# A change to a kernel

A Trainium2 kernel in raw Bass. Each change is traced through the code before it is run; then its result is given, and at the end why.

## The inputs

From the reference program:

~~~python
D_MODEL = 1024
BATCH = 1
SEQ = 256
DEPTH = 1
RWKV_HEADS = 8
RWKV_HEAD_DIM = 64
RWKV_WIDTH = RWKV_HEADS * RWKV_HEAD_DIM
DECAY_LORA = 64
AAA_LORA = 64
MV_LORA = 32
GATE_LORA = 128
LN_X_EPS = 64e-5
MOBA_HEADS = 8
MOBA_HEAD_DIM = 64
MOBA_WIDTH = MOBA_HEADS * MOBA_HEAD_DIM
MOBA_BLOCK = 256
MOBA_TOPK = 3
Q_CHUNK = 128
REL_BUCKETS = 32
REL_MAX_DIST = 128
N_GROUPS = 4
EXPERTS_PER_GROUP = 8
N_EXPERTS = N_GROUPS * EXPERTS_PER_GROUP
FINE_TOPK = 2
D_EXPERT = 512
MOE_CHUNK = 1024
NORM_EPS = 1e-6
QK_EPS = 1e-6
IN_WIDTH = 3 * RWKV_WIDTH + 3 * MOBA_WIDTH + 2 * D_MODEL
SPLITS = [RWKV_WIDTH, 2 * RWKV_WIDTH, 3 * RWKV_WIDTH,
          3 * RWKV_WIDTH + MOBA_WIDTH, 3 * RWKV_WIDTH + 2 * MOBA_WIDTH,
          3 * RWKV_WIDTH + 3 * MOBA_WIDTH, 3 * RWKV_WIDTH + 3 * MOBA_WIDTH + D_MODEL]
kernel_name = 'hybrid_rwkv7_moba_hmoe'
~~~

The reference program's inputs, by name, type and shape:

~~~text
x: float32 [1, 256, 1024]
norm_mix_g: float32 [1, 1024]
norm_ffn_g: float32 [1, 1024]
w_in: float32 [1, 1024, 5120]
mu_rkv: float32 [1, 3, 512]
mu_x: float32 [1, 3, 1024]
w0: float32 [1, 512]
w1: float32 [1, 1024, 64]
w2: float32 [1, 64, 512]
a0: float32 [1, 512]
a1: float32 [1, 1024, 64]
a2: float32 [1, 64, 512]
g1: float32 [1, 1024, 128]
g2: float32 [1, 128, 512]
k_k: float32 [1, 512]
k_a: float32 [1, 512]
r_k: float32 [1, 8, 64]
lnx_g: float32 [1, 512]
lnx_b: float32 [1, 512]
vres_mu: float32 [0, 1024]
vres_v0: float32 [0, 512]
vres_v1: float32 [0, 1024, 32]
vres_v2: float32 [0, 32, 512]
q_gain: float32 [1, 64]
k_gain: float32 [1, 64]
rel_bias: float32 [32, 8]
w_br_rwkv: float32 [1, 512, 1024]
w_br_moba: float32 [1, 512, 1024]
w_out: float32 [1, 1024, 1024]
w_grp: float32 [1, 1024, 4]
b_grp: float32 [1, 4]
w_exp: float32 [1, 1024, 32]
b_exp: float32 [1, 32]
w_gate: float32 [1, 32, 1024, 512]
w_up: float32 [1, 32, 1024, 512]
w_down: float32 [1, 32, 512, 1024]
~~~

## The kernel

This version passes the check below. Parts that the changes do not touch are left out, as marked.

~~~python
from contextlib import ExitStack
import concourse.bass as bass
from concourse import mybir
F32 = mybir.dt.float32
F32R = mybir.dt.float32r
I32 = mybir.dt.int32
U32 = mybir.dt.uint32
ALU = mybir.AluOpType
ACT = mybir.ActivationFunctionType
AX = mybir.AxisListType
P = 128
T, D = 256, 1024
TT, KD = T // P, D // P
CW = 512
CT = CW // P
H, HD = 8, 64
NG, EG = 4, 8
NE = NG * EG
FE = 512
S = 64
NC = T // S
MAXO = 2 * T // (S + 1)
# ... lines 23 to 32 left out
C_ID, C_BO, C_MK, C_TRI, C_ONE = 0, 128, 256, 256 + 7 * 128, 256 + 8 * 128
C_DESC = C_ONE + 128
C_EB = C_DESC + NG + NE
C_IP = C_EB + NE
C_UE = C_IP + 8
C_UB = C_UE + 3 * NE
C_M0T = C_UB + 3 * NE
C_EPS = C_M0T + P
NCONST = C_EPS + 2
V_GMIX, V_MRKV, V_MX, V_W0, V_A0, V_KK, V_KA, V_RK, V_LG, V_LB, V_QG, V_KG = 0, 8, 20, 44, 48, 52, 56, 60, 64, 68, 72, 73
NVEC = 74
def bcast(ap, axis, n):
    dims = [list(d) for d in ap.ap]
    dims.insert(axis, [0, n])
    return bass.AP(ap.tensor, ap.offset, dims)
def build(nc, x, norm_mix_g, norm_ffn_g, w_in, mu_rkv, mu_x, w0, w1, w2, a0, a1, a2, g1, g2, k_k, k_a, r_k,
          lnx_g, lnx_b, q_gain, k_gain, rel_bias, w_br_rwkv, w_br_moba, w_out, w_grp, b_grp, w_exp, b_exp,
          w_gate, w_up, w_down, consts, bias_consts, slot_rows, out):
    with ExitStack() as ctx:
# ... lines 52 to 58 left out
        banks = [ctx.enter_context(nc.psum_tensor(f"bank{i}", [P, 512], F32)) for i in range(8)]
        sem_names = (
            "consts vecs lora_w lora2 biasc xin xre "
            "rms0 rms1 xsn vecT PT xT xnT xsplit musplit "
            "hi lo_d lo_p half projev "
            "prefill prefset vecmm vec vecst hank lora lt sgm loraout gout "
            "sq ssum qkv qks qkn vtT vtok score nmx prob pnorm pT pTc av avc "
# ... lines 66 to 74 stand in the diff
        slot_in = [ctx.enter_context(nc.semaphore(f"s_slot{i}")) for i in range(NS)]
        bias_rows = nc.dram_tensor("bias_rows", [H, 384], F32).ap()
        xn2_dram = nc.dram_tensor("xn2_rows", [T, D], F32).ap()
        lists = nc.dram_tensor("slot_lists", [NE * T, 4], F32).ap()
        y_dram = nc.dram_tensor("expert_rows", [2 * T, D], F32).ap()
        def R(off, *dims, p0=0, p1=P):
            n = 1
            for d in dims:
                n *= d
            v = reg[p0:p1, off:off + n]
            if len(dims) == 2:
                return v.rearrange("p (a b) -> p a b", a=dims[0])
            if len(dims) == 3:
                return v.rearrange("p (a b c) -> p a b c", a=dims[0], b=dims[1])
            if len(dims) == 4:
                return v.rearrange("p (a b c d) -> p a b c d", a=dims[0], b=dims[1], c=dims[2])
            return v
# ... lines 92 to 105 left out
        cst = R(0, NCONST)
        ident, bones, tri, ones = (cst[:, o:o + P] for o in (C_ID, C_BO, C_TRI, C_ONE))
        masks = cst[:, C_MK:C_MK + 7 * P].rearrange("p (l n) -> p l n", l=7)
        VT = R(NCONST, NVEC)
        SM = NCONST + NVEC
        st_ = R(SM, 16)
# ... lines 112 to 119 left out
        over = R(SM + 80, 20)
        rowv = R(SM + 100, 2, 2, 4)
        addr = R(SM + 116, 2, 2)
        assert SM + 120 <= 2000
        eps, lnx_eps = (cst[:, C_EPS + i:C_EPS + i + 1] for i in range(2))
        O_XNT, O_AR, O_B, O_K, O_V, O_G, O_YR, O_YM = 2000, 4056, 6104, 7128, 8152, 9176, 10200, 11224
        xnT = R(O_XNT, KD, T + 1)
        xin = R(O_AR, TT, D)
        xrs = R(O_V, TT, D)
        AR = R(O_AR, CT, 2, 2, P)
        Bc = R(O_B, CT, T)
# ... lines 131 to 157 left out
        vtm = R(O_YR, TT, CW)
        xh, xl = (xs[:, i * 2048:(i + 1) * 2048].rearrange("p (k t) -> p k t", k=KD) for i in range(2))
        ysp = xs[:, :].rearrange("p (b q c t) -> p b q c t", b=2, q=2, c=CT)
# ... lines 161 to 166 stand in the diff
        ysb = [R(O_B + 1024 * b, 2, 512, p1=S) for b in range(2)]
        ty = R(O_YR, 512, p1=S)
        ub = R(O_YR + 512, 512, p1=S)
# ... lines 170 to 175 stand in the diff
            k = 8 if kind in ("cols", "rows") else 4
            return ring[:, slot, :].rearrange("p (k n) -> p k n", k=k)
# ... lines 178 to 187 left out
        def split_hi(eng, g, b, slot, kind, j, landed):
            landed()
            if not isinstance(g, int) or g >= NB:
                eng.wait_ge(s["half"], g - NB + 1)
            eng.activation(part_view(wh, b, kind), half_view(slot, kind, j), ACT.Copy).then_inc(s["hi"], 1)
        def split_lo(eng, g, b, slot, kind, j, which):
            k = 8 if kind == "cols" else 4
            q = slice(0, 3 * k // 4) if which == "lo_d" else slice(3 * k // 4, k)
            eng.wait_ge(s["hi"], g + 1)
            eng.tensor_tensor(part_view(wl, b, kind)[:, q, :], half_view(slot, kind, j)[:, q, :],
                              part_view(wh, b, kind)[:, q, :].bitcast(F32), ALU.subtract).then_inc(s[which], 1)
# ... lines 199 to 224 left out
        def first_hi(eng, i):
            c, j, kind, o = FIRST[i]
            split_hi(eng, 2 * PRE + o, (2 * PRE + o) % NB, c, kind, j, lambda: eng.wait_ge(slot_in[c], 16))
        def first_lo(eng, i, which):
            c, j, kind, o = FIRST[i]
            split_lo(eng, 2 * PRE + o, (2 * PRE + o) % NB, c, kind, j, which)
# ... lines 231 to 260 left out
        def _(sp):
# ... lines 262 to 268 left out
            def pre_load(c):
# ... lines 270 to 281 left out
                sp.dma_start(dst, src).then_inc(pre_in[c % 2], 16)
            for c in range(PRE):
                pre_load(c)
            def moe_load(slot, view, e):
                src = view[e] if isinstance(e, int) else view[bass.ds(e, 1)].rearrange("o p n -> (o p) n")
                sp.dma_start(ring[:, slot, :], src).then_inc(slot_in[slot], 16)
# ... lines 288 to 291 left out
            sp.wait_ge(s["prefill"], 16)
            sp.wait_ge(s["y"], 2)
# ... lines 294 to 296 left out
            sp.wait_ge(s["hm"], 8)
            moe_load(5, wg_v, 2)
            def step_loads(n, parity, first=True):
                for q, (view, e) in enumerate(((wg_v, n), (wd_v, n - 1), (wu_v, n))):
# ... lines 301 to 303 left out
                    sp.wait_ge(s["lo_d"], g)
                    sp.wait_ge(s["lo_p"], g)
# ... lines 306 to 312 left out
            sp.wait_ge(s["lo_d"], g)
            sp.wait_ge(s["lo_p"], g)
            moe_load(LAST % NS, wd_v, NE - 1)
            n_over = over_count(sp)
            with sp.If(n_over > 0):
                with sp.Fori(0, n_over) as i:
                    e = sp.value_load(over[0:1, bass.ds(i + 1, 1)].bitcast(I32), min_val=0, max_val=NE - 1)
                    g = 2 * PRE + 6 * NE + 6 * i
                    sp.wait_ge(s["lo_d"], g)
                    sp.wait_ge(s["lo_p"], g)
                    for q, view in enumerate((wg_v, wu_v, wd_v)):
                        moe_load(q, view, e)
            sp.wait_ge(s["lo_d"], 2 * PRE + 6 * NE)
            sp.wait_ge(s["lo_p"], 2 * PRE + 6 * NE)
# ... lines 327 to 336 stand in the diff
            def link(ins):
                chain[0] += 1
                ins.then_inc(s["ch_p"], 1)
                pool.wait_ge(s["ch_p"], chain[0])
            last_slot, last_token, last_row = (pool.to_reg(v) for v in (NE * T - 1, T - 1, 2 * T - 1))
            for w, lo, hi in ((w1, 0, 64), (a1, 64, 128), (g1, 128, 256)):
                pool.dma_start(WL[:, :, lo:hi], w[0].rearrange("(k p) n -> p k n", p=P)).then_inc(s["lora_w"], 16)
            pool.dma_start(R(O_G, 768, p1=32), bias_consts[0:32, 0:768]).then_inc(s["biasc"], 16)
            pool.dma_start(R(O_G + 768, 8, p1=32), rel_bias[:, :]).then_inc(s["biasc"], 16)
            pool.memset(sent, 1 << 20).then_inc(s["prefset"], 1)
            pool.wait_ge(s["prefset"], 1)
            pool.dma_start(lists.rearrange("(p a) w -> p (a w)", p=P).bitcast(I32), sent).then_inc(s["prefill"], 16)
# ... lines 349 to 355 left out
            pool.tensor_tensor(WL, WL, WM, ALU.subtract).then_inc(s["musplit"], 1)
# ... lines 357 to 366 left out
            for c in range(2):
                for b in range(2):
                    for u in range(4):
                        pool.wait_ge(s["gcp"], 8 * c + 4 * b + u + 1)
# ... lines 371 to 373 left out
                for lev in range(1, 7):
                    L = 6 * c + lev - 1
                    for b in range(2):
# ... lines 377 to 380 left out
                        pool.tensor_tensor(NTo[b], GRo[b][:, :, 0, :], bcast(masks[:, lev, :], 1, 4), ALU.mult)\
                            .then_inc(s["nt"], 1)
                    if L in LEVEL_LO:
# ... lines 384 to 389 stand in the diff
                for k in range(2):
                    pool.indirect_dma_start(
# ... lines 392 to 400 stand in the diff
            lview = lists.rearrange("(c s) w -> c s w", s=S)
            def list_rows(block_):
                return lview[block_] if isinstance(block_, int) else lview[bass.ds(block_, 1)].rearrange("o s w -> (o s) w")
            def load_tidx(n, b, row):
                if not isinstance(n, int) or n >= 2:
                    pool.wait_ge(s["xg"], 16 * (n - 1))
                pool.dma_start(tidx[0:S, b, :], list_rows(row)).then_inc(s["tidx"], 16)
            def gather(n, b):
                pool.wait_ge(s["tidx"], 16 * (n + 1))
                if not isinstance(n, int) or n >= 1:
                    pool.wait_ge(s["xg"], 16 * n)
# ... lines 412 to 414 left out
                pool.indirect_dma_start(
                    out=xg[b], out_offset=None, in_=xn2_dram[:, :],
                    in_offset=bass.IndirectOffsetOnAxis(ap=tidx[0:S, b, 0:1].bitcast(U32), axis=0),
                    bounds_check=last_token, oob_is_err=False).then_inc(s["xg"], 16)
            def load_vg(n, b, row):
# ... lines 420 to 424 left out
                pool.dma_start(vgb[0:S, b, :], list_rows(row)).then_inc(s["vg"], 16)
            def scatter(n, b):
# ... lines 427 to 429 left out
                pool.indirect_dma_start(
                    out=y_dram[:, :], out_offset=bass.IndirectOffsetOnAxis(ap=vgb[0:S, b, 1:2].bitcast(U32), axis=0),
                    in_=ysb[b].rearrange("p a n -> p (a n)"), in_offset=None, bounds_check=last_row,
                    oob_is_err=False).then_inc(s["sc"], 16)
            load_tidx(0, 0, 0)
# ... lines 435 to 442 stand in the diff
                if not tail:
                    gather(n + 1, 1 - b)
                moe_lo(pool, n, n0, 1, "lo_p")
# ... lines 446 to 500 left out
        def _(act):
# ... lines 502 to 541 left out
            def two(i):
                return banks[i][:, :].rearrange("p (a t) -> p a t", a=2)
# ... lines 544 to 551 left out
            def lora_outputs():
                act.wait_ge(s["loraout"], 1)
                for ct in range(CT):
                    act.activation(Kc[:, ct, :], banks[3 + ct // 2][:, T * (ct % 2):T * (ct % 2) + T], ACT.Sigmoid,
                                   bias=VT[:, V_W0 + ct:V_W0 + ct + 1]).then_inc(s["sgm"], 1)
                act.wait_ge(s["vecst"], 16)
                for ct in range(CT):
                    act.activation(Bc[:, ct, :], banks[(5, 0)[ct // 2]][:, T * (ct % 2):T * (ct % 2) + T], ACT.Sigmoid,
                                   bias=VT[:, V_A0 + ct:V_A0 + ct + 1]).then_inc(s["sgm"], 1)
# ... lines 561 to 564 left out
            def decays(ct):
                for c in range(2):
                    act.activation(EP[:, ct, c, 1:P + 1], cs[:, ct, P * c:P * c + P], ACT.Exp, scale=-DECAY,
                                   bias=cb[:, ct, c:c + 1]).then_inc(s["expd"], 1)
                    act.activation(EN[:, ct, P * c:P * c + P], cs[:, ct, P * c:P * c + P], ACT.Exp, scale=DECAY,
                                   bias=ncb[:, ct, c:c + 1]).then_inc(s["expd"], 1)
            def root(i, b0, b1):
                act.wait_ge(s["ssum"], i + 1)
                for j, bank_i in enumerate((b0, b1)):
                    act.activation(sqb[:, i, 512 * j:512 * j + 512], banks[bank_i][:, :], ACT.Sqrt, scale=1.0 / HD,
                                   bias=eps).then_inc(s["qks"], 1)
# ... lines 576 to 606 left out
            def exps(h):
                act.wait_ge(s["nmx"], h + 1)
                for q, (lo, hi) in enumerate(((0, 256), (256, 384))):
                    act.activation(PR[:, h % 3, lo:hi], banks[6 + h % 2][:, lo:hi], ACT.Exp, bias=mx[:, h, q:q + 1],
                                   accum_out=rs[:, h, q:q + 1]).then_inc(s["prob"], 1)
# ... lines 612 to 614 left out
            def head_out(h):
                hp = slice(HD * (h % 2), HD * (h % 2) + HD)
                act.wait_ge(s["av"], h + 1)
                act.activation(ym[hp, h // 2, :], banks[6 + h % 2][hp, 0:T], ACT.Copy).then_inc(s["avc"], 1)
            for c in range(2):
# ... lines 620 to 666 left out
                act.activation(Ub, banks[1][:, :], ACT.Copy).then_inc(s["uc"], 1)
# ... lines 668 to 670 left out
            def y_hi(b, src):
                act.activation(ysp[:, b, 0], src, ACT.Copy).then_inc(s["ysplit"], 1)
# ... lines 673 to 687 left out
            act.dma_start(xrs, x[0].rearrange("(a p) d -> p a d", p=P)).then_inc(s["xre"], 16)
            pre_hi(act, 23)
            pre_hi(act, 24)
# ... lines 691 to 717 stand in the diff
            act.activation(R(O_B + 100, 2), R(O_B + 100, 2), ACT.Exp).then_inc(s["gates"], 1)
            def t_gate(n, extra=False):
                act.wait_ge(s["half"], gate_done(n, extra))
                if not isinstance(n, int) or n >= 1:
                    act.wait_ge(s["gf"], n)
                act.activation(tg, banks[0][S:2 * S, :], ACT.Copy).then_inc(s["tg"], 1)
            def t_up(n):
                act.wait_ge(s["half"], up_done(n))
                if not isinstance(n, int) or n >= 1:
                    act.wait_ge(s["uf"], n)
                act.activation(tu, banks[1][S:2 * S, :], ACT.Copy).then_inc(s["tu"], 1)
            def sigm(n):
                act.wait_ge(s["gf"], n + 1)
                if not isinstance(n, int) or n >= 1:
                    act.wait_ge(s["m"], n)
                act.activation(sg, gf, ACT.Sigmoid).then_inc(s["sg"], 1)
            def t_down(n, j, late=False):
                act.wait_ge(s["half"], down_done(n, j, late))
# ... lines 736 to 746 stand in the diff
                    t_down(n - 2, 1)
                moe_hi(act, n, n0, 1)
# ... lines 749 to 780 left out
        def _(dve):
            chain = [0]
            def link(ins):
                chain[0] += 1
                ins.then_inc(s["ch_d"], 1)
                dve.wait_ge(s["ch_d"], chain[0])
            def flink(ins, name, count):
                ins.then_inc(s[name], 1)
                dve.wait_ge(s[name], count)
# ... lines 790 to 864 left out
            dve.tensor_tensor(Bc, Bc, EN, ALU.mult).then_inc(s["bk"], 1)
# ... lines 866 to 897 left out
            for c in range(2):
                for b in range(2):
                    n = 2 * c + b
                    dve.wait_ge(s["gl"], n + 1)
                    dve.wait_ge(s["gsel"], 4 * n + 4)
                    for q in range(2):
                        v = XXo[b].rearrange("p (v q) x i -> p q v x i", q=2)[:, q, :, 0, :]
                        link(dve.tensor_tensor(v, banks[4 + q][:, 0:2 * P].rearrange("p (u i) -> p u i", u=2),
                                               bcast(cst[:, C_M0T:C_M0T + P], 1, 2), ALU.mult))
                    link(dve.tensor_tensor(XXo[b][:, :, 1, :], GRo[b][:, :, 0, :], bcast(masks[:, 0, :], 1, 4), ALU.mult))
                    for q in range(2):
                        ins = dve.tensor_tensor(XXo[b][:, :, q, :], XXo[b][:, :, q, :], bcast(ident, 1, 4), ALU.add)
                    ins.then_inc(s["x0"], 1)
                for lev in range(1, 7):
                    L = 6 * c + lev - 1
# ... lines 913 to 919 stand in the diff
                            v = XXo[b][:, 2 * i:2 * i + 2]
                            ins = dve.tensor_tensor(v, v, banks[3 * b + 1 + i][:, :].rearrange("p (u q i) -> p u q i", u=2, q=2),
                                                    ALU.add)
# ... lines 923 to 939 left out
            def two(i):
                return banks[i][:, :].rearrange("p (a t) -> p a t", a=2)
# ... lines 942 to 961 left out
            dve.tensor_tensor(ysp[:, 1, 1], ym, ysp[:, 1, 0].bitcast(F32), ALU.subtract).then_inc(s["ylo"], 1)
            dve.wait_ge(s["ysplit"], 2)
            dve.tensor_tensor(ysp[:, 0, 1], yr, ysp[:, 0, 0].bitcast(F32), ALU.subtract).then_inc(s["ylo"], 1)
            def mix(g):
                j, br = (g - 20) % 2, 1 - (g - 20) // 2
                for i in range(2):
                    q = 4 * j + 2 * i
                    dve.wait_ge(s["half"], g + 1)
                    src = two(2 * (g % 2) + i)
                    sig = Z[:, 8 * br + q:8 * br + q + 2, :]
                    if g < 22:
                        dve.tensor_tensor(hTm[:, q:q + 2, :], src, sig, ALU.mult).then_inc(s["hm"], 1)
                    else:
                        link(dve.tensor_tensor(Bc[:, 2 * i:2 * i + 2, :], src, sig, ALU.mult))
                        dve.wait_ge(s["hm"], 4)
                        dve.tensor_tensor(hTm[:, q:q + 2, :], hTm[:, q:q + 2, :], Bc[:, 2 * i:2 * i + 2, :], ALU.add)\
                           .then_inc(s["hm"], 1)
            mix(20)
            pre_lo(dve, 22, "lo_d")
            mix(21)
# ... lines 982 to 991 stand in the diff
                    pre_lo(dve, g + 2, "lo_d")
# ... lines 993 to 1006 stand in the diff
            one1, one2, sel, key = (R(O_B + 128 + 64 * i, 2, NE) for i in range(4))
            lem = R(O_B + 384, 2, NE)
            cum = R(O_B + 448, 2, NE)
# ... lines 1010 to 1020 stand in the diff
                link(dve.tensor_tensor(tmp, tmp, bcast(desc, 1, 2), ALU.mult))
                link(dve.tensor_reduce(km, tmp, AX.X, ALU.max))
                link(dve.tensor_tensor(onehot, tmp, bcast(km, 2, n), ALU.is_equal))
            first_max(ggrp, gk, lg[:, :, 0:NG], sm[:, 0, :], descg, NG, sm[:, 1, :])
            flink(dve.tensor_tensor(eg, lg[:, :, 0:NG], bcast(sm[:, 0, :], 2, NG), ALU.subtract), "rt", 1)
# ... lines 1026 to 1034 left out
            flink(dve.tensor_tensor(d21, sm[:, 4, :], sm[:, 2, :], ALU.subtract), "rt", 2)
            flink(dve.tensor_tensor(sel, one1, one2, ALU.add), "cum", 1)
            dve.wait_ge(s["gates"], 2)
# ... lines 1038 to 1041 left out
            dve.wait_ge(s["rte"], 16)
            dve.tensor_copy(rowv[:, :, 0, 2], sm[:, 6, :])
            dve.tensor_tensor(rowv[:, :, 1, 2], sm[:, 6, :], d21, ALU.mult)
            dve.wait_ge(s["cumd"], 1)
            link(dve.tensor_tensor(cum, banks[5][:, 0:2 * NE].rearrange("p (a n) -> p a n", a=2),
                                   bcast(cst[:, C_EB:C_EB + NE], 1, 2), ALU.add))
            for k, oh in enumerate((one1, one2)):
                link(dve.tensor_tensor(key, oh, cum, ALU.mult))
# ... lines 1050 to 1073 stand in the diff
                    dve.wait_ge(s["half"], up_done(n - 2))
                src = banks[6][:, :].rearrange("p (k t) -> p k t", k=KD)
                flink(dve.tensor_copy(xsx[b][:, :, 0:S], src), "xsx", 2 * n + 1)
                dve.tensor_tensor(xsx[b][:, :, S:2 * S], src, xsx[b][:, :, 0:S].bitcast(F32), ALU.subtract)\
                   .then_inc(s["xsx"], 1)
            def fold_gate(n):
                dve.wait_ge(s["tg"], n + 1)
                dve.tensor_tensor(gf, banks[0][0:S, :], tg, ALU.add).then_inc(s["gf"], 1)
# ... lines 1082 to 1093 left out
            def hsplit(n, late=False):
                dve.wait_ge(s["hT"], n + 1)
                if not isinstance(n, int) or n >= 1:
                    dve.wait_ge(s["half"], down_done(n - 1, 1, late))
# ... lines 1098 to 1101 left out
            def fold_down(n, b, j):
                dve.wait_ge(s["ty"], 2 * n + j + 1)
                if j == 0 and (not isinstance(n, int) or n >= 2):
                    dve.wait_ge(s["sc"], 16 * (n - 1))
# ... lines 1106 to 1113 stand in the diff
                moe_lo(dve, n, n0, 0, "lo_d")
                gated(n - 1, 1 - b)
# ... lines 1116 to 1124 left out
                moe_lo(dve, n, n0, 4, "lo_d")
                fold_gate(n)
                moe_lo(dve, n, n0, 5, "lo_d")
# ... lines 1128 to 1133 stand in the diff
            step(NE - 2, NE - 2)
            step(NE - 1, NE - 1, tail=True)
            last_lo(dve, 0, "lo_d")
# ... lines 1137 to 1144 left out
            with dve.If(n_over > 0):
                with dve.Fori(0, n_over) as i:
# ... lines 1147 to 1152 left out
                    for q in range(3, 6):
                        over_lo(dve, i, q, "lo_d")
                    hidden(n)
                    hsplit(n, late=True)
                    dve.wait_ge(s["sc"], 16 * n)
# ... lines 1158 to 1166 stand in the diff
            pe.wait_ge(s["vecs"], 16 * 14)
            pe.transpose(banks[6][:, 0:NVEC], R(O_K, P, p1=NVEC), ident[0:NVEC, 0:NVEC]).then_inc(s["vecT"], 1)
            pe.wait_ge(s["biasc"], 32)
            pe.matmul(banks[7][0:H, 0:NV], R(O_G + 768, H, p1=32), R(O_G, NV, p1=32), start=True, stop=True)\
              .then_inc(s["vecmm"], 1)
            pe.wait_ge(s["xsn"], TT)
# ... lines 1173 to 1178 left out
            def passes(bank_ap, stat, mov, first, last, fresh):
                for i, (a, b) in enumerate(((0, 0), (0, 1), (1, 0))):
                    ins = pe.matmul(bank_ap, stat[a], mov[b], start=(first and i == 0 and fresh),
                                    stop=(last and i == 2), skip_group_check=True)
                return ins
            def ready(g):
                pe.wait_ge(s["lo_d"], g + 1)
                pe.wait_ge(s["lo_p"], g + 1)
            def project(g):
# ... lines 1188 to 1198 left out
                ins.then_inc(s["half"], 1)
# ... lines 1200 to 1257 left out
            def heads_of(h):
                return slice(HD * (h % 2), HD * (h % 2) + HD), h // 2
            def scores(h):
                hp, ct = heads_of(h)
# ... lines 1262 to 1279 left out
            def values(h):
                hp, ct = heads_of(h)
# ... lines 1282 to 1289 left out
            def early_gap(L):
# ... lines 1291 to 1293 left out
                if L == 1:
                    pe.wait_ge(s["vtok"], 2)
                    to_tokens(Bc, 0, 6).then_inc(s["tokT"], 1)
# ... lines 1297 to 1314 left out
            for c in range(2):
                tok = slice(P * c, P * c + P)
                if c == 1:
# ... lines 1318 to 1325 stand in the diff
                            pe.wait_ge(s["gcp"], 8 * c + u + 1)
# ... lines 1327 to 1332 stand in the diff
                for lev in range(1, 7):
                    L = 6 * c + lev - 1
# ... lines 1335 to 1346 stand in the diff
                        ins.then_inc(s["t1"], 1)
                    early_gap(L)
# ... lines 1349 to 1354 stand in the diff
                            pe.matmul(o[:, c0:c0 + P], XXo[b][:, u, 1, :], T1o[b][:, u, :], start=True, stop=True)
                            ins = pe.matmul(o[:, c0 + P:c0 + 2 * P], T1o[b][:, u, :], XXo[b][:, u, 1, :],
# ... lines 1357 to 1360 left out
                if c == 0:
                    pe.wait_ge(s["tok"], 4)
                for h in range(H):
                    hp, ct = heads_of(h)
# ... lines 1365 to 1378 left out
                if c == 0:
                    for h in range(H):
                        hp, ct = heads_of(h)
# ... lines 1382 to 1386 left out
                for h in range(H):
                    hp, ct = heads_of(h)
# ... lines 1389 to 1406 left out
            for g in range(20, 24):
# ... lines 1408 to 1410 left out
                if g >= 22:
                    pe.wait_ge(s["hm"], 2 * (g - 21))
                br = 1 - (g - 20) // 2
                h_, l_ = part_view(wh, g % NB, "br"), part_view(wl, g % NB, "br")
                for q in range(4):
                    for k in range(CT):
                        ins = passes(banks[2 * (g % 2) + q // 2][:, T * (q % 2):T * (q % 2) + T],
# ... lines 1418 to 1424 stand in the diff
                    pe.wait_ge(s["x2"], g - 25)
                h_, l_ = part_view(wh, g % NB, "cols"), part_view(wl, g % NB, "cols")
# ... lines 1427 to 1452 stand in the diff
            pe.matmul(banks[5][:, NE:2 * NE], tri, sel[:, 1, :], start=True, stop=False)
            pe.matmul(banks[5][:, NE:2 * NE], ones, sel[:, 0, :], start=False, stop=True)
            pe.matmul(banks[5][:, 2 * NE:3 * NE], ones, sel[:, 0, :], start=True, stop=False)
            pe.matmul(banks[5][:, 2 * NE:3 * NE], ones, sel[:, 1, :], start=False, stop=True).then_inc(s["cumd"], 1)
            def turn_x(n, b):
                pe.wait_ge(s["xg"], 16 * (n + 1))
# ... lines 1459 to 1472 left out
            def gate_half(n, b, g, buf, j):
# ... lines 1474 to 1479 left out
                ins.then_inc(s["half"], 1)
            def up_half(n, b, g, buf, j):
# ... lines 1482 to 1485 left out
                ins.then_inc(s["half"], 1)
# ... lines 1487 to 1546 left out
def shape_constants():
# ... lines 1548 to 1553 left out
    for lev in range(7):
        half = 1 << lev
# ... lines 1556 to 1604 left out
~~~

## The check

Each version is built for the chip and then run in the instruction-level simulator with its race detector on. The run must end, and the outputs must be finite and agree with the reference within bounds. A version can fail by a data race, a semaphore race, a deadlock, NaN or inf, wrong values, a read of memory that it has not written, or a refusal by the build. The simulator fills memory that was never written with NaN and refuses most reads of bytes that still belong to an earlier tile.

## Change 1, to the kernel above

~~~diff
--- before.py
+++ after.py
@@ -66,9 +66,9 @@
             "rk_sq rk_ss rk_nr cs cbias ebc expd ar bk bonus bons bonv tokT tok v_ch "
             "gram gcp gsel gl x0 nt t1 t1c dx xx z zc u uc y yc st stc st1 "
             "lnm lnc lnsq lnv lnve lnsd yr ysplit ylo "
-            "hm hsplit x2 r2 r2s r2q xn2 gbc xn2st xn2T xn2Tc wr logit rt rte cum cumd gates addr lists ovf zero "
+            "hm hhi hlo r2s x2 x2T x2Tc r2 r2q rn xn2r xn2 gbc xn2st xn2T xn2Tc wr wrg logit rt rte cum cumd gates addr lists ovf zero "
             "tidx vg xg xgT xsx tg gf sg m tu uf h hT hs ty y_ sc "
-            "ychunk fin out ch_d ch_a ch_p"
+            "ychunk0 ychunk1 fin out ch_d ch_a ch_p"
         ).split()
         s = {n: ctx.enter_context(nc.semaphore("s_" + n)) for n in sem_names}
         pre_in = [ctx.enter_context(nc.semaphore(f"s_pre{i}")) for i in range(2)]
@@ -161,6 +161,7 @@
         xsx = [xs[:, b * 1024:(b + 1) * 1024].rearrange("p (k m) -> p k m", k=KD) for b in range(2)]
         xsh = xs[:, 2048:2560].rearrange("p (k m) -> p k m", k=FE // P)
         hTm = R(O_AR, KD, T)
+        hh, hl = xl, xh
         LEVEL_LO = {0: 13, 1: 14, 10: 15, 11: 16}
         xg = [R(O_AR + 1024 * b, D, p1=S) for b in range(2)]
         tg, tu, gf, sg = (R(O_XNT + 512 * i, FE, p1=S) for i in range(4))
@@ -170,6 +171,8 @@
         hb = R(O_YM, 512, p1=S)
         Wr = R(O_YM, KD, NG + NE)
         brc = R(O_YM + KD * (NG + NE), NG + NE)
+        gcol = R(O_YM + 324, 4, 2)
+        sq2 = R(O_YM + 332, 2, 4)
         gbc = R(O_YR, D)
         yall = A(CHUNK, TT, 2 * D)
         def chunk_view(slot, kind):
@@ -327,10 +330,11 @@
             sp.wait_ge(s["sc"], 16 * NE + 16 * n_over)
             for a in range(TT):
                 sp.dma_start(yall[:, a, :], y_dram[2 * P * a:2 * P * (a + 1), :].rearrange("(p k) d -> p (k d)", k=2))\
-                  .then_inc(s["ychunk"], 16)
-            sp.wait_ge(s["fin"], 1)
-            sp.dma_start(out[0].rearrange("(a p) d -> p a d", p=P), xrs).then_inc(s["out"], 16)
-            sp.wait_ge(s["out"], 16)
+                  .then_inc(s[f"ychunk{a}"], 16)
+            for a in range(TT):
+                sp.wait_ge(s["fin"], a + 1)
+                sp.dma_start(out[0, P * a:P * a + P, :], xrs[:, a, :]).then_inc(s["out"], 16)
+            sp.wait_ge(s["out"], 16 * TT)
         @block.gpsimd
         def _(pool):
             chain = [0]
@@ -384,6 +388,18 @@
                         pre_lo(pool, LEVEL_LO[L], "lo_p")
             for g in range(17, 28):
                 pre_lo(pool, g, "lo_p")
+            for i in range(3):
+                first_lo(pool, i, "lo_p")
+            pool.wait_ge(s["gbc"], 16)
+            pool.wait_ge(s["rn"], 1)
+            xn2 = R(O_XNT, TT, D)
+            for a in range(TT):
+                pool.tensor_scalar(xn2[:, a, :], xrs[:, a, :], st_[:, 6 + a:7 + a], None, ALU.mult).then_inc(s["xn2r"], 1)
+                pool.wait_ge(s["xn2r"], a + 1)
+                pool.tensor_tensor(xn2[:, a, :], xn2[:, a, :], gbc, ALU.mult).then_inc(s["xn2"], 1)
+            pool.wait_ge(s["logit"], 1)
+            for b in range(2):
+                pool.memset(xg[b], 0.0).then_inc(s["zero"], 1)
             pool.wait_ge(s["prefill"], 16)
             pool.wait_ge(s["addr"], 1)
             for a in range(TT):
@@ -392,9 +408,6 @@
                         out=lists[:, :], out_offset=bass.IndirectOffsetOnAxis(ap=addr[:, a, k:k + 1].bitcast(U32), axis=0),
                         in_=rowv[:, a, k, :], in_offset=None, bounds_check=last_slot, oob_is_err=False)\
                         .then_inc(s["lists"], 16)
-            pool.wait_ge(s["logit"], 1)
-            for b in range(2):
-                pool.memset(xg[b], 0.0).then_inc(s["zero"], 1)
             pool.wait_ge(s["zero"], 2)
             pool.wait_ge(s["lists"], 64)
             pool.wait_ge(s["xn2st"], 16)
@@ -435,8 +448,7 @@
             gather(0, 0)
             load_tidx(1, 1, NC)
             load_vg(0, 0, 0)
-            for i in range(4):
-                first_lo(pool, i, "lo_p")
+            first_lo(pool, 3, "lo_p")
             def step(n, n0, tail=False):
                 b = n0 % 2
                 moe_lo(pool, n, n0, 0, "lo_p")
@@ -691,27 +703,34 @@
             pre_hi(act, 25)
             act.wait_ge(s["ylo"], 2)
             act.dma_start(gbc, bcast(norm_ffn_g[0], 0, P)).then_inc(s["gbc"], 16)
-            act.dma_start(Wr[:, :, 0:NG], w_grp[0].rearrange("(k p) n -> p k n", p=P)).then_inc(s["wr"], 16)
-            act.dma_start(Wr[:, :, NG:NG + NE], w_exp[0].rearrange("(k p) n -> p k n", p=P)).then_inc(s["wr"], 16)
+            for j in range(4):
+                act.dma_start(Wr[:, 2 * j:2 * j + 2, 0:NG], w_grp[0, 256 * j:256 * j + 256].rearrange("(p q) n -> p q n", q=2))\
+                   .then_inc(s["wr"], 16)
+                act.dma_start(Wr[:, 2 * j:2 * j + 2, NG:NG + NE], w_exp[0, 256 * j:256 * j + 256].rearrange("(p q) n -> p q n", q=2))\
+                   .then_inc(s["wr"], 16)
+            act.dma_start(gcol, norm_ffn_g[0].rearrange("(j p q) -> p j q", j=4, q=2)).then_inc(s["wr"], 16)
             act.dma_start(brc[:, 0:NG], bcast(b_grp[0], 0, P)).then_inc(s["wr"], 16)
             act.dma_start(brc[:, NG:NG + NE], bcast(b_exp[0], 0, P)).then_inc(s["wr"], 16)
-            act.wait_ge(s["hm"], 8)
-            act.wait_ge(s["half"], 24)
-            act.activation(xh, hTm, ACT.Copy).then_inc(s["hsplit"], 1)
+            for n, (lo, hi) in ((6, (0, 4)), (7, (4, 6)), (8, (6, 8))):
+                act.wait_ge(s["hm"], n)
+                act.activation(hh[:, lo:hi], hTm[:, lo:hi], ACT.Copy).then_inc(s["hhi"], 1)
             pre_hi(act, 26)
             pre_hi(act, 27)
-            act.wait_ge(s["x2"], 4)
-            junk2 = R(O_B, D)
-            for a in range(TT):
-                act.activation(junk2, xrs[:, a, :], ACT.Square, accum_out=st_[:, a:a + 1]).then_inc(s["r2"], 1)
-                act.wait_ge(s["r2"], a + 1)
-            act.activation(st_[:, 4:6], st_[:, 0:2], ACT.Sqrt, scale=1.0 / D, bias=eps).then_inc(s["r2q"], 1)
+            junk2 = R(O_B, 256)
+            for j in range(4):
+                act.wait_ge(s["x2"], j + 1)
+                for a in range(TT):
+                    act.activation(junk2, xrs[:, a, 256 * j:256 * j + 256], ACT.Square,
+                                   accum_out=sq2[:, a, j:j + 1]).then_inc(s["r2"], 1)
+                    act.wait_ge(s["r2"], TT * j + a + 1)
+                if j < 3:
+                    act.wait_ge(s["x2T"], j + 1)
+                    act.activation(hTm[:, 2 * j:2 * j + 2, :], two(j), ACT.Copy).then_inc(s["x2Tc"], 1)
+                    first_hi(act, j)
+            act.wait_ge(s["r2s"], 1)
+            act.activation(st_[:, 4:6], st_[:, 2:4], ACT.Sqrt, scale=1.0 / D, bias=eps).then_inc(s["r2q"], 1)
             act.wait_ge(s["xn2"], TT)
             act.dma_start(xn2_dram.rearrange("(a p) d -> p a d", p=P), R(O_XNT, TT, D)).then_inc(s["xn2st"], 16)
-            for q in range(4):
-                act.wait_ge(s["xn2T"], q + 1)
-                act.activation(hTm[:, 2 * q:2 * q + 2, :], banks[q][:, :].rearrange("p (a t) -> p a t", a=2), ACT.Copy)\
-                   .then_inc(s["xn2Tc"], 1)
             act.wait_ge(s["rt"], 1)
             act.activation(R(O_B + 80, 2, NG), R(O_B + 80, 2, NG), ACT.Exp).then_inc(s["gates"], 1)
             act.wait_ge(s["rt"], 2)
@@ -736,11 +755,9 @@
                 if not isinstance(n, int) or n >= 1 or j:
                     act.wait_ge(s["y_"], 2 * n + j)
                 act.activation(ty, banks[2 + j][S:2 * S, :], ACT.Copy).then_inc(s["ty"], 1)
-            for i in range(4):
-                first_hi(act, i)
-                if i == 3:
-                    t_gate(0)
-                    sigm(0)
+            first_hi(act, 3)
+            t_gate(0)
+            sigm(0)
             def step(n, n0):
                 moe_hi(act, n, n0, 0)
                 if not isinstance(n, int) or n >= 2:
@@ -913,7 +930,6 @@
                     for b in range(2):
                         n = 2 * L + b
                         dve.wait_ge(s["dx"], n + 1)
-                        dve.wait_ge(s["x0"], 2 * c + 2)
                         if n >= 2:
                             dve.wait_ge(s["xx"], n - 1)
                         for i in range(2):
@@ -982,10 +998,15 @@
             pre_lo(dve, 23, "lo_d")
             mix(22)
             pre_lo(dve, 24, "lo_d")
+            def h_lo(n, lo, hi):
+                dve.wait_ge(s["hhi"], n)
+                dve.tensor_tensor(hl[:, lo:hi], hTm[:, lo:hi], hh[:, lo:hi].bitcast(F32), ALU.subtract).then_inc(s["hlo"], 1)
+            dve.wait_ge(s["half"], 24)
+            h_lo(1, 0, 4)
             mix(23)
+            h_lo(2, 4, 6)
+            h_lo(3, 6, 8)
             pre_lo(dve, 25, "lo_d")
-            dve.wait_ge(s["hsplit"], 1)
-            dve.tensor_tensor(xl, hTm, xh.bitcast(F32), ALU.subtract).then_inc(s["hsplit"], 1)
             dve.wait_ge(s["xre"], 16)
             for g in range(24, 28):
                 if g < 26:
@@ -993,14 +1014,18 @@
                 dve.wait_ge(s["half"], g + 1)
                 v = xrs[:, :, 256 * (g - 24):256 * (g - 23)]
                 dve.tensor_tensor(v, v, two(4 + g % 2), ALU.add).then_inc(s["x2"], 1)
+                if g == 25:
+                    dve.wait_ge(s["wr"], 16 * 11)
+                    dve.tensor_tensor(Wr, Wr, bcast(gcol.rearrange("p j q -> p (j q)"), 2, NG + NE), ALU.mult)\
+                       .then_inc(s["wrg"], 1)
+            dve.wait_ge(s["x2T"], 4)
+            dve.tensor_copy(hTm[:, 6:8, :], two(3)).then_inc(s["x2Tc"], 1)
+            dve.wait_ge(s["r2"], 8)
+            dve.tensor_reduce(st_[:, 2:4], sq2, AX.X, ALU.add).then_inc(s["r2s"], 1)
+            for i in range(3):
+                first_lo(dve, i, "lo_d")
             dve.wait_ge(s["r2q"], 1)
-            link(dve.reciprocal(st_[:, 6:8], st_[:, 4:6]))
-            dve.wait_ge(s["gbc"], 16)
-            dve.wait_ge(s["x2"], 4)
-            xn2 = R(O_XNT, TT, D)
-            for a in range(TT):
-                dve.scalar_tensor_tensor(out=xn2[:, a, :], in0=xrs[:, a, :], scalar=st_[:, 6 + a:7 + a], in1=gbc,
-                                         op0=ALU.mult, op1=ALU.mult).then_inc(s["xn2"], 1)
+            flink(dve.reciprocal(st_[:, 6:8], st_[:, 4:6]), "rn", 1)
             lg = R(O_B, 2, NG + NE)
             eg = R(O_B + 80, 2, NG)
             d21 = R(O_B + 100, 2)
@@ -1010,11 +1035,12 @@
             sm = R(O_B + 520, 8, 2)
             ggrp = R(O_B + 540, 2, NG)
             gk = R(O_B + 550, 2, NG)
-            cnt = R(O_B + 560, NE)
             descg, desce = cst[:, C_DESC:C_DESC + NG], cst[:, C_DESC + NG:C_DESC + NG + NE]
-            dve.wait_ge(s["wr"], 64)
             dve.wait_ge(s["logit"], 1)
-            link(dve.tensor_tensor(lg, banks[4][:, 0:2 * (NG + NE)].rearrange("p (a n) -> p a n", a=2), bcast(brc, 1, 2), ALU.add))
+            for a in range(TT):
+                ins = dve.scalar_tensor_tensor(out=lg[:, a, :], in0=banks[6 + a][:, 0:NG + NE], scalar=st_[:, 6 + a:7 + a],
+                                               in1=brc, op0=ALU.mult, op1=ALU.add)
+            link(ins)
             def first_max(onehot, tmp, val, m_, desc, n, km):
                 link(dve.tensor_reduce(m_, val, AX.X, ALU.max))
                 link(dve.tensor_tensor(tmp, val, bcast(m_, 2, n), ALU.is_equal))
@@ -1050,24 +1076,6 @@
                 link(dve.tensor_reduce(sm[:, k, :], key, AX.X, ALU.add))
                 ins = dve.tensor_copy(addr[:, :, k].bitcast(U32), sm[:, k, :])
             ins.then_inc(s["addr"], 1)
-            fl = R(O_B + 600, 3, NE, p1=1)
-            fl96 = R(O_B + 600, 3 * NE, p1=1)
-            inc = R(O_B + 700, 3 * NE, p1=1)
-            of = R(O_B + 100 + 4, 20, p1=1)
-            link(dve.tensor_copy(cnt[0:1, :], banks[5][0:1, 2 * NE:3 * NE]))
-            for c in range(3):
-                ins = dve.tensor_scalar(fl[:, c, :], cnt[0:1, :], S * (c + 1) + 0.5, None, ALU.is_gt)
-            link(ins)
-            link(dve.tensor_tensor_scan(inc, ones[0:1, 0:3 * NE], fl96, 0.0, ALU.mult, ALU.add))
-            link(dve.tensor_copy(over[0:1, 0:1].bitcast(I32), inc[:, 3 * NE - 1:3 * NE]))
-            link(dve.tensor_tensor(inc, inc, fl96, ALU.mult))
-            for w_, (o, col) in enumerate(((1, C_UE), (9, C_UB))):
-                for i in range(MAXO):
-                    link(dve.tensor_scalar(fl96, inc, float(i + 1), None, ALU.is_equal))
-                    link(dve.tensor_tensor(fl96, fl96, cst[0:1, col:col + 3 * NE], ALU.mult))
-                    link(dve.tensor_reduce(of[:, 0:1], fl96, AX.X, ALU.add))
-                    link(dve.tensor_copy(over[0:1, o + i:o + i + 1].bitcast(I32), of[:, 0:1]))
-            dve.sem_inc(s["ovf"], 1)
             def xsplit(n, b):
                 dve.wait_ge(s["xgT"], n + 1)
                 if not isinstance(n, int) or n >= 2:
@@ -1106,8 +1114,7 @@
                 dve.tensor_tensor(ysb[b][:, j, :], banks[2 + j][0:S, :], ty, ALU.add).then_inc(s["y_"], 1)
             dve.wait_ge(s["half"], 2 * PRE)
             xsplit(0, 0)
-            for i in range(4):
-                first_lo(dve, i, "lo_d")
+            first_lo(dve, 3, "lo_d")
             fold_gate(0)
             def step(n, n0, head=False, tail=False):
                 b = n0 % 2
@@ -1128,6 +1135,26 @@
                 fold_down(n - 1, 1 - b, 0)
             xsplit(1, 1)
             step(1, 1, head=True)
+            q0 = slice(S, S + 1)
+            cnt, inc = R(O_XNT, NE)[q0], R(O_XNT + 32, 3 * NE)[q0]
+            fl = R(O_XNT + 128, 3, NE)[q0]
+            fl96 = R(O_XNT + 128, 3 * NE)[q0]
+            eq, pick = (R(O_XNT + 256 + 768 * i, MAXO, 3 * NE)[q0] for i in range(2))
+            of = R(O_XNT + 224, 8)[q0]
+            dve.wait_ge(s["xn2st"], 16)
+            link(dve.tensor_copy(cnt, banks[5][q0, 2 * NE:3 * NE]))
+            for c in range(3):
+                ins = dve.tensor_scalar(fl[:, c, :], cnt, S * (c + 1) + 0.5, None, ALU.is_gt)
+            link(ins)
+            link(dve.tensor_tensor_scan(inc, ones[q0, 0:3 * NE], fl96, 0.0, ALU.mult, ALU.add))
+            link(dve.tensor_copy(over[0:1, 0:1].bitcast(I32), inc[:, 3 * NE - 1:3 * NE]))
+            link(dve.tensor_tensor(inc, inc, fl96, ALU.mult))
+            link(dve.tensor_tensor(eq, bcast(inc, 1, MAXO), bcast(cst[q0, C_IP:C_IP + MAXO], 2, 3 * NE), ALU.is_equal))
+            for o, col in ((1, C_UE), (9, C_UB)):
+                link(dve.tensor_tensor(pick, eq, bcast(cst[q0, col:col + 3 * NE], 1, MAXO), ALU.mult))
+                link(dve.tensor_reduce(of[:, 0:MAXO], pick, AX.X, ALU.add))
+                link(dve.tensor_copy(over[0:1, o:o + MAXO].bitcast(I32), of[:, 0:MAXO]))
+            dve.sem_inc(s["ovf"], 1)
             with dve.Fori(0, (NE - 4) // 2) as it:
                 for j in range(2):
                     step(2 * it + 2 + j, 2 + j)
@@ -1158,9 +1185,10 @@
                     for j in range(2):
                         dve.wait_ge(s["ty"], 2 * n + j + 1)
                         dve.tensor_tensor(ysb[0][:, j, :], banks[2 + j][0:S, :], ty, ALU.add).then_inc(s["y_"], 1)
-            dve.wait_ge(s["ychunk"], 32)
-            link(dve.tensor_tensor(xrs, xrs, yall[:, :, 0:D], ALU.add))
-            dve.tensor_tensor(xrs, xrs, yall[:, :, D:2 * D], ALU.add).then_inc(s["fin"], 1)
+            for a in range(TT):
+                dve.wait_ge(s[f"ychunk{a}"], 16)
+                link(dve.tensor_tensor(xrs[:, a], xrs[:, a], yall[:, a, 0:D], ALU.add))
+                dve.tensor_tensor(xrs[:, a], xrs[:, a], yall[:, a, D:2 * D], ALU.add).then_inc(s["fin"], 1)
         @block.tensor
         def _(pe):
             pe.wait_ge(s["consts"], 16)
@@ -1318,8 +1346,6 @@
                     pe.wait_ge(s["yc"], 1)
                     pe.wait_ge(s["stc"], 1)
                 for b in range(2):
-                    if b == 1:
-                        pe.wait_ge(s["x0"], 2 * c + 1)
                     for u in range(4):
                         hp, ct = heads_of(4 * b + u)
                         if b == 1:
@@ -1327,6 +1353,10 @@
                         ar = AR[hp, ct, c].rearrange("p a i -> p (a i)")
                         pe.matmul(banks[u][:, 0:256], Bc[hp, ct, tok], ar, start=True, stop=True)
                         pe.matmul(banks[u][:, 256:512], Kc[hp, ct, tok], ar, start=True, stop=True).then_inc(s["gram"], 1)
+                    if b == 1:
+                        pe.wait_ge(s["x0"], 2 * c + 1)
+                    for u in range(4):
+                        hp, ct = heads_of(4 * b + u)
                         ins = pe.matmul(banks[4 + u % 2][:, P * (u // 2):P * (u // 2) + P], AR[hp, ct, c, 0, :], Bc[hp, ct, tok],
                                         start=True, stop=True)
                     ins.then_inc(s["gl"], 1)
@@ -1335,12 +1365,12 @@
                     for b in range(2):
                         n = 2 * L + b
                         pe.wait_ge(s["nt"], n + 1)
-                        pe.wait_ge(s["x0"], 2 * c + 2)
+                        pe.wait_ge(s["x0"], 2 * c + 1 + b)
                         if n >= 2:
                             pe.wait_ge(s["xx"], n - 1)
                             pe.wait_ge(s["t1c"], n - 1)
                         if lev == 1:
-                            pe.wait_ge(s["gcp"], 8 * c + 8)
+                            pe.wait_ge(s["gcp"], 8 * c + 5 + 3 * b)
                         for u in range(4):
                             ins = pe.matmul(banks[3 * b][:, P * u:P * u + P], NTo[b][:, u, :], XXo[b][:, u, 0, :],
                                             start=True, stop=True)
@@ -1349,6 +1379,9 @@
                     for b in range(2):
                         n = 2 * L + b
                         pe.wait_ge(s["t1c"], n + 1)
+                        if lev == 1:
+                            pe.wait_ge(s["gcp"], 8 * c + 7 + b)
+                            pe.wait_ge(s["x0"], 2 * c + 1 + b)
                         for u in range(4):
                             o = banks[3 * b + 1 + u // 2]
                             c0 = 256 * (u % 2)
@@ -1418,7 +1451,21 @@
                                      (h_[:, k, P * q:P * q + P], l_[:, k, P * q:P * q + P]),
                                      (ysp[:, br, 0, k, :], ysp[:, br, 1, k, :]), k == 0, k == CT - 1, True)
                 ins.then_inc(s["half"], 1)
-            pe.wait_ge(s["hsplit"], 2)
+            NR_ = NG + NE
+            def turn_x2(j):
+                pe.wait_ge(s["x2"], j + 1)
+                v = xrs[:, :, 256 * j:256 * j + 256].rearrange("p a (c q) -> p a q c", q=2)
+                for q in range(2):
+                    for a in range(TT):
+                        ins = pe.transpose(banks[j][:, T * q + P * a:T * q + P * a + P], v[:, a, q, :], ident)
+                ins.then_inc(s["x2T"], 1)
+            def logits(j):
+                pe.wait_ge(s["x2Tc"], j + 1)
+                for a in range(TT):
+                    for k in (2 * j, 2 * j + 1):
+                        ins = pe.matmul(banks[6 + a][:, 0:NR_], hTm[:, k, P * a:P * a + P], Wr[:, k, :],
+                                        start=(k == 0), stop=(k == KD - 1))
+                return ins
             for g in range(24, 28):
                 ready(g)
                 if g >= 26:
@@ -1427,26 +1474,18 @@
                 for a in range(TT):
                     tk = slice(P * a, P * a + P)
                     for k in range(KD):
-                        ins = passes(banks[4 + g % 2][:, T * a:T * a + T], (xh[:, k, tk], xl[:, k, tk]),
+                        if g == 24 and a == 0 and k in (0, 4, 6):
+                            pe.wait_ge(s["hlo"], (1, 2, 3)[(0, 4, 6).index(k)])
+                        ins = passes(banks[4 + g % 2][:, T * a:T * a + T], (hh[:, k, tk], hl[:, k, tk]),
                                      (h_[:, k, :], l_[:, k, :]), k == 0, k == KD - 1, True)
                 ins.then_inc(s["half"], 1)
-            pe.wait_ge(s["xn2"], TT)
-            xn2 = R(O_XNT, TT, D)
-            for q in range(4):
-                for k in (2 * q, 2 * q + 1):
-                    for a in range(TT):
-                        o = T * (k % 2) + P * a
-                        ins = pe.transpose(banks[q][:, o:o + P], xn2[:, a, P * k:P * k + P], ident)
-                ins.then_inc(s["xn2T"], 1)
-            pe.wait_ge(s["xn2Tc"], 4)
-            pe.wait_ge(s["wr"], 64)
-            pe.wait_ge(s["x2"], 4)
-            NR_ = NG + NE
-            for a in range(TT):
-                for k in range(KD):
-                    ins = pe.matmul(banks[4][:, NR_ * a:NR_ * a + NR_], hTm[:, k, P * a:P * a + P], Wr[:, k, :],
-                                    start=(k == 0), stop=(k == KD - 1))
-            ins.then_inc(s["logit"], 1)
+                if g >= 25:
+                    turn_x2(g - 25)
+            pe.wait_ge(s["wrg"], 1)
+            for j in range(3):
+                logits(j)
+            turn_x2(3)
+            logits(3).then_inc(s["logit"], 1)
             pe.wait_ge(s["cum"], 1)
             sel = R(O_B + 256, 2, NE)
             pe.matmul(banks[5][:, 0:NE], tri, sel[:, 0, :], start=True, stop=True)
~~~

### Trace

1. Hunks in diff order.
 - Semaphore names: `hsplit`, `xn2T`, `xn2Tc`, `ychunk` go; `hhi hlo x2T x2Tc rn xn2r wrg ychunk0 ychunk1` come.
 - Views: `hh, hl = xl, xh`; `gcol` (8 columns) and `sq2` (8) after `brc` in O_YM.
 - SP: output stored per token tile on `ychunk{a}` and `fin`.
 - Pool: three `first_lo` moved earlier; `xn2` computed on Pool; memset of `xg` before the list scatters.
 - ACT: `Wr` loaded in row pairs; `hhi` in three parts; squares in quarters; copies of transposed x2; `first_hi` 0 to 2 earlier.
 - DVE: one `x0` wait removed; `h_lo`; gain folded into `Wr`; `sq2` reduced; logits scaled from banks 6 and 7; overflow table moved after `step(1, 1)` onto partition 64; final sum per tile.
 - PE: `x0` and `gcp` waits regrouped; transposes of x2 and logits woven into g = 25 to 27.

2. Gram. Does moving the `x0` wait let b=1 overwrite a bank in use? Banks 0 to 3 for b=1 wait `gcp` 8c+u+1, the copy of bank u. Banks 4 and 5 are read by DVE for `x0`, and `pe.wait_ge(s["x0"], 2 * c + 1)` now stands before the second `gl` group. Level 1: t1 for b=0 writes bank 0, needing copy 8c+5, and the new value is 8c+5+0. For b=1 it writes bank 3 and waits 8c+8. The dx products of b=0 write banks 1 and 2, needing 8c+7; b=1 writes 4 and 5 after `x0` 2c+2. Also `nt` comes only after Pool has waited for all eight copies. Every bank is covered.

3. The removed `dve.wait_ge(s["x0"], 2 * c + 2)`: DVE updates `XXo[b]` after `dx` n+1, which PE raises after waiting `x0` 2c+1+b. The dependency is carried through PE.

4. `hh` is xs columns 2048 to 4095, which is `ysp[:, 1]`, read by g=20 and 21 (br=1). ACT writes it at `hm` 6, raised by `mix(22)` after `half` 23. `hl` is columns 0 to 2047, `ysp[:, 0]`, read by 22 and 23; DVE waits `half` 24. `hm` 6 means q 0..3 final, 7 means 4..5, 8 means 6..7, matching (0,4),(4,6),(6,8). PE at g=24 waits `hlo` 1, 2, 3 at k = 0, 4, 6. The aliases are safe.

5. `Wr`. The DMAs number 4·2+1+2 = 11, and DVE waits 176. Row 256j+2p+q lands at partition p, slot 2j+q. `turn_x2` views columns as `(c q)`, so transpose q of quarter j puts channel 256j+2c+q on partition c, at bank columns T·q+P·a; `two(j)` copies that to `hTm` slot 2j+q. `gcol` uses `(j p q)`, the same order. The permutation agrees. O_YM use: 288 + 36 = 324, then 332, then 340; no overlap, and `ym` is free after `ylo` 2.

6. Are `x2Tc` increments from two engines a semaphore race? ACT gives 1 to 3. DVE's copy waits `x2T` 4, which PE raises only after `logits(2)` has waited for 3. So no wait can be met by the wrong increment.
 `hTm` overwritten at `x2T` 1: the older readers `hhi` and `h_lo` precede `hlo` 3, which PE consumed before `half` 25.

7. Banks. `turn_x2(0..3)` write banks 0 to 3, last read by `mix(22)` and `mix(23)`, both ahead of the first `x2` on DVE. Logits accumulate in banks 6 and 7, one group per bank with start at k=0 only. The Trainium skill's PSUM page says `first_mm` clears bits over its own bank only, so the interleaved transposes do not disturb them. `turn_x(0)` reuses bank 6 after `xg`, hence after `addr`, hence after DVE has read the logits. `junk2` overlaps `lg`, but DVE waited `r2` 8.

8. Cycle check. ACT `first_hi(i)` waits `half` up to 28+o-NB+1. NB's line is left out. The overflow work `range(3, 6)` and keeping only index 3 late fit NB=3, giving 26, 27, 28 for o = 0..2. PE reaches 28 after g=27, which needs `x2` 2 and the 26/27 splits, all issued before. With NB=2 index 2 would ask for 29 and stall; the printed lines do not establish NB=2. Then DVE: `x2T` 4 needs `wrg` (raised at g=25) and `x2Tc` 3; `r2` 8 needs `x2` 4; `r2s` leads to `r2q` and `rn`; Pool then makes `xn2`, ACT stores it. Pool's `first_lo` needs `hi` 31, raised before ACT waits `r2s`. No cycle found under that value.

9. Pool's `xn2`: SBUF operands only, a [P,1] scalar, with a wait on `xn2r` between the multiply and the in-place gain. `rn` follows every `x2`, so `xrs` is final; `gbc` is awaited. xg memsets wait `logit`, after PE's last read of `hTm`. The logits then become x2·(gW)·rstd + b, equal to the old formula up to rounding.

10. Overflow table on partition 64. O_XNT's `tg, tu, gf, sg` cover partitions 0 to 63 only; `xn2` was stored, and DVE waits `xn2st` 16. Columns: cnt 0–31, inc 32–127, fl 128–223, of 224–231, eq 256–927, pick 1024–1695; disjoint. MAXO = 512//65 = 7, so 9+7 = 16 ≤ 20. Counts come from an all-ones product, the same on every partition. All SBUF pairs start in one quadrant, so the VectorE page's hang clause is not met. `ovf` is raised after a link. Remaining questions: does `C_IP` hold 1..7 on partition 64, and does bank 5 stay untouched through the first expert steps? The filling of constants and some MoE matmuls are left out; printed MoE banks are 0, 1, 2, 3 and 6. The eight `C_IP` columns sit beside `C_UE`, `C_UB`; nothing printed contradicts it.

11. Ending: each tile waits its own `ychunk{a}` 16, one DMA each; `fin` 1 and 2 release the two stores; `out` must reach 32 = 16·TT. This also stops one DMA's partial increments filling another's wait. Nine names replace four on the printed list.

12. Weighing: no certain fault. The riskiest new access is the overflow table's late read of bank 5 and its scratch on O_XNT partition 64; the latter is closed by `dve.wait_ge(s["xn2st"], 16)`, the former only by the banks printed. NB is the second uncertainty. The forecast is a pass.

Verdict before the run: it passes the check (chance of passing: 83 in 100).

### Result

The version passed the check.

## Why change 1 passed

A near version failed with a data race:

~~~text
PsumBankConflict: PSUM bank conflict (core 0): DVE READ(bank4) and the earlier PE WRITE(bank4) both use PSUM bank 4, partitions 0-31, and nothing orders them: the earlier instruction is PE instruction #675 and engine DVE is only synchronized with PE instructions through #666.
Prior Instruction I-3355 :  PE Matmult out=[dt.float32@bank4_set+384:[[512, 128], [1, 128]]] in=[dt.float32@reg_set+6872:[[12248, 64], [1, 128]], dt.float32@reg_set+5592:[[12248, 64], [1, 128]]] start_tensor_calc=True stop_tensor_calc=True tile_size=(64, 128) tile_position=(0, 0) 
[cut]
~~~

From that version to this one:

~~~diff
--- before.py
+++ after.py
@@ -920,5 +920,5 @@
                     for q in range(2):
                         v = XXo[b].rearrange("p (v q) x i -> p q v x i", q=2)[:, q, :, 0, :]
-                        link(dve.tensor_tensor(v, banks[4 + q][:, 2 * P * b:2 * P * b + 2 * P].rearrange("p (u i) -> p u i", u=2),
+                        link(dve.tensor_tensor(v, banks[4 + q][:, 0:2 * P].rearrange("p (u i) -> p u i", u=2),
                                                bcast(cst[:, C_M0T:C_M0T + P], 1, 2), ALU.mult))
                     link(dve.tensor_tensor(XXo[b][:, :, 1, :], GRo[b][:, :, 0, :], bcast(masks[:, 0, :], 1, 4), ALU.mult))
@@ -1349,5 +1349,4 @@
                     for u in range(4):
                         hp, ct = heads_of(4 * b + u)
-                        o = 256 * b + P * (u // 2)
                         if b == 1:
                             pe.wait_ge(s["gcp"], 8 * c + u + 1)
@@ -1355,5 +1354,9 @@
                         pe.matmul(banks[u][:, 0:256], Bc[hp, ct, tok], ar, start=True, stop=True)
                         pe.matmul(banks[u][:, 256:512], Kc[hp, ct, tok], ar, start=True, stop=True).then_inc(s["gram"], 1)
-                        ins = pe.matmul(banks[4 + u % 2][:, o:o + P], AR[hp, ct, c, 0, :], Bc[hp, ct, tok],
+                    if b == 1:
+                        pe.wait_ge(s["x0"], 2 * c + 1)
+                    for u in range(4):
+                        hp, ct = heads_of(4 * b + u)
+                        ins = pe.matmul(banks[4 + u % 2][:, P * (u // 2):P * (u // 2) + P], AR[hp, ct, c, 0, :], Bc[hp, ct, tok],
                                         start=True, stop=True)
                     ins.then_inc(s["gl"], 1)
~~~

The place most easily broken is the second half (`b == 1`) of the Gram stage. DVE reads banks 4 and 5 for the first half while PE, freed by `gcp`, may already be writing the second half's left products there.

The change moves `pe.wait_ge(s["x0"], 2 * c + 1)` from before the second half's Gram products to just before its `banks[4 + u % 2]` products. Each DVE read of `banks[4 + q]` goes through `link`, and `x0` is raised only after both. So for c=0 PE waits for 1, for c=1 for 3, and the first half's reads are finished. Gram banks 0 to 3 keep their `gcp` waits.

The near version gave the halves different columns, `o = 256 * b + P * (u // 2)`, and had no `x0` wait there. The message's write at `bank4_set+384` is b=1, u=2: 256+128. DVE was synchronized only through #666; at three matmuls per u, #675 is u=2. The columns were disjoint, but the bank and partitions 0-31 were shared. The rule, that two engines may not use one bank in one quadrant unordered, is in the message; the PSUM page of the Trainium skill agrees, disjoint columns included. The passing version on a chip: not run.

The trace in hindsight. The forecast was right. Step 2 decided it: it names DVE's reads of banks 4 and 5 and the `x0` wait before the second `gl` group.

Step 1, "`hsplit`, `xn2T`, `xn2Tc`, `ychunk` go": false; `xn2T xn2Tc` stay in the list, so two names go. Step 11, "Nine names replace four": nine replace two. Step 1, "logits woven into g = 25 to 27": `logits(0)` to `logits(2)` come after that loop; only `turn_x2(0)` to `turn_x2(2)` are inside it.

Step 8 inferred NB=3 and took the offsets of `FIRST` as the index, both from left-out lines. Step 10 left open `C_IP` and bank 5. The pass shows that the simulator's run neither stalled nor raced there; the values in `C_IP` are tested only if some expert overflowed, which is not printed.

To carry over. When a wait is moved later past some matmuls, check that it still precedes the first write to any PSUM bank another engine is reading, where nothing else orders that write after the read; separate columns of the same bank and quadrant give no protection.
